# Expert-layer synchronisation cleanup: output and gain semaphores merged, one wait dropped before the tile copy, first vector step unrolled from its loop

A Trainium2 kernel in raw Bass, reviewed for correctness before it was run.

## The reference

~~~python
import math
import jax, jax.numpy as jnp
from jax import lax
import numpy as np
D_MODEL = 1024
BATCH = 1
SEQ = 512
DEPTH = 1
N_FOURIER_GROUPS = 4
FOURIER_GROUP_DIM = 128
FOURIER_WIDTH = N_FOURIER_GROUPS * FOURIER_GROUP_DIM
DIL_PATTERNS = ((128, 1), (512, 4), (2048, 16))
N_DIL_GROUPS = 3
HEADS_PER_DIL_GROUP = 4
DIL_HEAD_DIM = 64
DIL_HEADS = N_DIL_GROUPS * HEADS_PER_DIL_GROUP
DIL_WIDTH = DIL_HEADS * DIL_HEAD_DIM
DIL_OUT_WIDTH = HEADS_PER_DIL_GROUP * DIL_HEAD_DIM
MEM_LEN = 256
MEM_HEADS = 4
MEM_HEAD_DIM = 128
MEM_WIDTH = MEM_HEADS * MEM_HEAD_DIM
N_BRANCHES = 3
COL_A_END = FOURIER_WIDTH
COL_B_END = COL_A_END + 3 * DIL_WIDTH
COL_C_END = COL_B_END + MEM_WIDTH
COL_TOTAL = COL_C_END + N_BRANCHES * D_MODEL
REL_BUCKETS = 32
REL_MAX_DIST = 1024
PEER_HEADS = 8
PEER_KEYS = 128
PEER_EXPERTS = PEER_KEYS * PEER_KEYS
PEER_QUERY_DIM = 128
PEER_HALF = PEER_QUERY_DIM // 2
PEER_TOPK = 16
PEER_CHUNK = 128
ALPHA = (2.0 * DEPTH) ** 0.25
BETA = (8.0 * DEPTH) ** -0.25
LN_EPS = 1e-5
NEG_INF = -1e30
kernel_name = "hybrid_fnet_dilated_memattn_peer_deepnorm"
def layer_norm(x, g, b):
    xf = x.astype(jnp.float32)
    mu = jnp.mean(xf, -1, keepdims=True)
    var = jnp.mean(jnp.square(xf - mu), -1, keepdims=True)
    y = (xf - mu) * lax.rsqrt(var + LN_EPS) * g.astype(jnp.float32) + b.astype(jnp.float32)
    return y.astype(x.dtype)
def t5_bucket(rel):
    half = REL_BUCKETS // 2
    max_exact = half // 2
    ret = jnp.where(rel > 0, half, 0)
    n = jnp.abs(rel)
    nf = jnp.maximum(n, 1).astype(jnp.float32)
    large = max_exact + (jnp.log(nf / max_exact) / math.log(REL_MAX_DIST / max_exact)
                         * (half - max_exact)).astype(jnp.int32)
    large = jnp.minimum(large, half - 1)
    return ret + jnp.where(n < max_exact, n, large)
def fourier_mix(u):
    f = jnp.fft.fftn(u.astype(jnp.float32), axes=(1, 3), norm="ortho")
    return jnp.real(f).astype(u.dtype)
def dilated_window_attention(q, k, v, bias_table, window, dilation):
    bsz, seq, heads, hd = q.shape
    steps = window // (2 * dilation)
    blk = steps
    sub_len = seq // dilation
    n_blk = -(-sub_len // blk)
    pad_len = n_blk * blk
    def sub(t):
        return t.reshape(bsz, sub_len, dilation, heads, hd)
    qs = jnp.pad(sub(q), ((0, 0), (0, pad_len - sub_len), (0, 0), (0, 0), (0, 0)))
    qs = qs.reshape(bsz, n_blk, blk, dilation, heads, hd)
    def windows(t):
        tp = jnp.pad(sub(t), ((0, 0), (blk, pad_len - sub_len + blk), (0, 0), (0, 0), (0, 0)))
        tp = tp.reshape(bsz, n_blk + 2, blk, dilation, heads, hd)
        return jnp.concatenate([tp[:, :-2], tp[:, 1:-1], tp[:, 2:]], axis=2)
    kw, vw = windows(k), windows(v)
    s = jnp.einsum('bnqrhc,bnkrhc->bnrhqk', qs, kw,
                   preferred_element_type=jnp.float32) * (hd ** -0.5)
    step_off = jnp.arange(3 * blk)[None, :] - blk - jnp.arange(blk)[:, None]
    band = jnp.abs(step_off) <= steps
    key_step = jnp.arange(n_blk)[:, None] * blk + jnp.arange(3 * blk)[None, :] - blk
    inside = (key_step >= 0) & (key_step < sub_len)
    mask = band[None] & inside[:, None, :]
    bias = jnp.transpose(bias_table[t5_bucket(step_off * dilation)], (2, 0, 1)).astype(jnp.float32)
    s = jnp.where(mask[None, :, None, None], s + bias[None, None, None], NEG_INF)
    m = jnp.max(s, -1, keepdims=True)
    p = jnp.exp(s - m)
    den = jnp.sum(p, -1)
    o = jnp.einsum('bnrhqk,bnkrhc->bnqrhc', p, vw.astype(jnp.float32))
    o = o / jnp.transpose(den, (0, 1, 4, 2, 3))[..., None]
    lse = jnp.transpose(m[..., 0] + jnp.log(den), (0, 1, 4, 2, 3))
    o = o.reshape(bsz, pad_len, dilation, heads, hd)[:, :sub_len].reshape(bsz, seq, heads, hd)
    lse = lse.reshape(bsz, pad_len, dilation, heads)[:, :sub_len].reshape(bsz, seq, heads)
    return o, lse
def mixing_sublayer(h, mem, rel_bias, w_in, b_in, w_a, w_b, w_c, w_mem_kv, w_o, ln_g, ln_b):
    bsz, seq, d = h.shape
    z = h @ w_in + b_in
    za = z[..., :COL_A_END].reshape(bsz, seq, N_FOURIER_GROUPS, FOURIER_GROUP_DIM)
    y_a = fourier_mix(za).reshape(bsz, seq, FOURIER_WIDTH) @ w_a
    qkv = z[..., COL_A_END:COL_B_END].reshape(bsz, seq, 3, N_DIL_GROUPS, HEADS_PER_DIL_GROUP, DIL_HEAD_DIM)
    outs, lses = [], []
    for g, (win, dil) in enumerate(DIL_PATTERNS):
        o, lse = dilated_window_attention(
            qkv[:, :, 0, g], qkv[:, :, 1, g], qkv[:, :, 2, g],
            rel_bias[:, g * HEADS_PER_DIL_GROUP:(g + 1) * HEADS_PER_DIL_GROUP], win, dil)
        outs.append(o)
        lses.append(lse)
    wts = jax.nn.softmax(jnp.stack(lses), axis=0)
    o_b = jnp.einsum('gbsh,gbshc->bshc', wts, jnp.stack(outs)).astype(h.dtype)
    y_b = o_b.reshape(bsz, seq, DIL_OUT_WIDTH) @ w_b
    q_c = z[..., COL_B_END:COL_C_END].reshape(bsz, seq, MEM_HEADS, MEM_HEAD_DIM)
    kv = (mem @ w_mem_kv).reshape(bsz, mem.shape[1], 2, MEM_HEADS, MEM_HEAD_DIM)
    sc = jnp.einsum('bshc,bmhc->bhsm', q_c, kv[:, :, 0],
                    preferred_element_type=jnp.float32) * (MEM_HEAD_DIM ** -0.5)
    pc = jax.nn.softmax(sc, axis=-1).astype(h.dtype)
    y_c = jnp.einsum('bhsm,bmhc->bshc', pc, kv[:, :, 1]).reshape(bsz, seq, MEM_WIDTH) @ w_c
    gates = jax.nn.sigmoid(z[..., COL_C_END:].reshape(bsz, seq, N_BRANCHES, d))
    merged = gates[:, :, 0] * y_a + gates[:, :, 1] * y_b + gates[:, :, 2] * y_c
    return layer_norm(ALPHA * h + merged @ w_o, ln_g, ln_b)
def peer_sublayer(h, w_pq, sub_keys1, sub_keys2, u_tab, v_tab, ln_g, ln_b):
    bsz, seq, d = h.shape
    n_tok = bsz * seq
    xt = h.reshape(n_tok, d)
    q = (xt @ w_pq).reshape(n_tok, PEER_HEADS, 2, PEER_HALF).astype(jnp.float32)
    s1 = jnp.einsum('thc,kc->thk', q[:, :, 0], sub_keys1.astype(jnp.float32))
    s2 = jnp.einsum('thc,kc->thk', q[:, :, 1], sub_keys2.astype(jnp.float32))
    v1, i1 = lax.top_k(s1, PEER_TOPK)
    v2, i2 = lax.top_k(s2, PEER_TOPK)
    cand = (v1[..., :, None] + v2[..., None, :]).reshape(n_tok, PEER_HEADS, PEER_TOPK * PEER_TOPK)
    sc, ic = lax.top_k(cand, PEER_TOPK)
    e1 = jnp.take_along_axis(i1, ic // PEER_TOPK, axis=-1)
    e2 = jnp.take_along_axis(i2, ic % PEER_TOPK, axis=-1)
    experts = (e1 * PEER_KEYS + e2).reshape(n_tok, PEER_HEADS * PEER_TOPK)
    gate = jax.nn.softmax(sc, axis=-1).reshape(n_tok, PEER_HEADS * PEER_TOPK).astype(h.dtype)
    n_chunks = n_tok // PEER_CHUNK
    def chunk_fn(args):
        xc, ec, gc = args
        act = jax.nn.gelu(jnp.einsum('tkd,td->tk', u_tab[ec], xc), approximate=False)
        return jnp.einsum('tk,tkd->td', gc * act, v_tab[ec])
    y = lax.map(chunk_fn, (xt.reshape(n_chunks, PEER_CHUNK, d),
                           experts.reshape(n_chunks, PEER_CHUNK, -1),
                           gate.reshape(n_chunks, PEER_CHUNK, -1)))
    y = y.reshape(bsz, seq, d)
    return layer_norm(ALPHA * h + y, ln_g, ln_b)
def setup_inputs(seed: int = 0) -> dict:
    key = jax.random.key(seed)
    ks = jax.random.split(key, 24)
    f32 = jnp.float32
    def nrm(k, shape, scale):
        return jax.random.normal(k, shape, f32) * scale
    return {
        "x": nrm(ks[0], (BATCH, SEQ, D_MODEL), 1.0),
        "mem": nrm(ks[1], (BATCH, MEM_LEN, D_MODEL), 1.0),
        "rel_bias": nrm(ks[2], (REL_BUCKETS, DIL_HEADS), 0.5),
        "ln0_g": 1.0 + nrm(ks[3], (D_MODEL,), 0.02),
        "ln0_b": nrm(ks[4], (D_MODEL,), 0.02),
        "w_in": nrm(ks[5], (DEPTH, D_MODEL, COL_TOTAL), D_MODEL ** -0.5),
        "b_in": nrm(ks[6], (DEPTH, COL_TOTAL), 0.02),
        "w_a": nrm(ks[7], (DEPTH, FOURIER_WIDTH, D_MODEL), FOURIER_WIDTH ** -0.5),
        "w_b": nrm(ks[8], (DEPTH, DIL_OUT_WIDTH, D_MODEL), DIL_OUT_WIDTH ** -0.5),
        "w_c": nrm(ks[9], (DEPTH, MEM_WIDTH, D_MODEL), MEM_WIDTH ** -0.5),
        "w_mem_kv": nrm(ks[10], (DEPTH, D_MODEL, 2 * MEM_WIDTH), D_MODEL ** -0.5),
        "w_o": nrm(ks[11], (DEPTH, D_MODEL, D_MODEL), BETA * D_MODEL ** -0.5),
        "ln1_g": 1.0 + nrm(ks[12], (DEPTH, D_MODEL), 0.02),
        "ln1_b": nrm(ks[13], (DEPTH, D_MODEL), 0.02),
        "w_pq": nrm(ks[14], (DEPTH, D_MODEL, PEER_HEADS * PEER_QUERY_DIM), D_MODEL ** -0.5),
        "sub_keys1": nrm(ks[15], (DEPTH, PEER_KEYS, PEER_HALF), PEER_HALF ** -0.5),
        "sub_keys2": nrm(ks[16], (DEPTH, PEER_KEYS, PEER_HALF), PEER_HALF ** -0.5),
        "u_tab": nrm(ks[17], (DEPTH, PEER_EXPERTS, D_MODEL), D_MODEL ** -0.5),
        "v_tab": nrm(ks[18], (DEPTH, PEER_EXPERTS, D_MODEL), BETA),
        "ln2_g": 1.0 + nrm(ks[19], (DEPTH, D_MODEL), 0.02),
        "ln2_b": nrm(ks[20], (DEPTH, D_MODEL), 0.02),
    }
def reference(x, mem, rel_bias, ln0_g, ln0_b, w_in, b_in, w_a, w_b, w_c, w_mem_kv, w_o,
              ln1_g, ln1_b, w_pq, sub_keys1, sub_keys2, u_tab, v_tab, ln2_g, ln2_b):
    h = layer_norm(x, ln0_g, ln0_b)
    for l in range(DEPTH):
        h = mixing_sublayer(h, mem, rel_bias, w_in[l], b_in[l], w_a[l], w_b[l], w_c[l],
                            w_mem_kv[l], w_o[l], ln1_g[l], ln1_b[l])
        h = peer_sublayer(h, w_pq[l], sub_keys1[l], sub_keys2[l], u_tab[l], v_tab[l],
                          ln2_g[l], ln2_b[l])
    return h
_drawn_inputs = setup_inputs
def setup_inputs(seed=0):
    import zlib
    import numpy as np
    out = dict(_drawn_inputs(seed))
    spreads = {}
    factors = {'b_in': 3.191, 'ln2_g': 2.836, 'ln2_b': 2.949}
    for name, (base, spread) in spreads.items():
        noise = np.random.default_rng([zlib.crc32(name.encode()), seed]).standard_normal(out[name].shape)
        drawn = base * np.exp(spread * noise) if base else spread * noise
        out[name] = __import__('jax').numpy.asarray(drawn.astype(out[name].dtype))
    for name, factor in factors.items():
        out[name] = (out[name] * factor).astype(out[name].dtype)
    return out
~~~

## The kernel before

This version passed the check below.

Parts that the change does not touch are left out, as marked.

~~~python
from contextlib import ExitStack
import math
import numpy as np
import concourse.bass as bass
from concourse import mybir
F32 = mybir.dt.float32
U32 = mybir.dt.uint32
I32 = mybir.dt.int32
ALU = mybir.AluOpType
ACT = mybir.ActivationFunctionType
AX = mybir.AxisListType
P = 128
D = 1024
SEQ = 512
TILES = SEQ // P
DK = D // P
MEM = 256
CHUNK = 256
RING = 4
BANKS = 8
BUCKETS = 32
DIL_HEADS = 4
HD = 64
DELTAS = 2 * P
TABLES = 2 * TILES - 1 + 2
ALPHA = 2.0 ** 0.25
EPS = 1e-5
RSQRT_GUESS = float(0x5F3759DF)
SCALE_B = HD ** -0.5
SCALE_C = 128 ** -0.5
ZA, QK, VV, QC, GA = range(0, 2), range(2, 8), range(8, 11), range(11, 13), range(13, 25)
HEADS = 8
TOPK = 16
KEYS = 128
STEPS = TILES * HEADS
LOWEST = -3.0e38
# ... lines 37 to 51 left out
def plan():
# ... lines 53 to 82 left out
    N = TILES * DIL_HEADS
# ... lines 84 to 132 left out
def build(nc, x, mem, rel_bias, ln0_g, ln0_b, w_in, b_in, w_a, w_b, w_c, w_mem_kv, w_o,
          ln1_g, ln1_b, w_pq, sub_keys1, sub_keys2, u_tab, v_tab, ln2_g, ln2_b,
          c_onehot, c_mask, c_chan, c_cos, c_sin, out):
    beta_dram = nc.dram_tensor("beta_rows", [DIL_HEADS, TABLES, DELTAS], F32).ap()
    rows = lambda t: t[0].rearrange("(m r) d -> r m d", r=TILES)
    x_rows, out_rows = rows(x), rows(out)
    with ExitStack() as outer:
        def keep(name, shape, dt=F32):
            return outer.enter_context(nc.sbuf_tensor(name, shape, dt))
# ... lines 142 to 144 left out
        h1 = fh[:, 8192:12288].rearrange("p (r d) -> p r d", r=TILES)
        with ExitStack() as ctx:
            mixing(nc, ctx, fh, ident, scores, h1, x_rows, mem, rel_bias, ln0_g, ln0_b, w_in, b_in, w_a, w_b, w_c,
                   w_mem_kv, w_o, ln1_g, ln1_b, w_pq, sub_keys1, sub_keys2,
                   c_onehot, c_mask, c_chan, c_cos, c_sin, beta_dram)
        build_peer(nc, h1, scores, u_tab[0], v_tab[0], ident, ln2_g, ln2_b, out_rows)
def mixing(nc, ctx, fh, ident, scores, h1, x_rows, mem, rel_bias, ln0_g, ln0_b, w_in, b_in, w_a, w_b, w_c,
           w_mem_kv, w_o, ln1_g, ln1_b, w_pq, sub_keys1, sub_keys2,
           c_onehot, c_mask, c_chan, c_cos, c_sin, beta_dram):
    def sb(name, shape, dt=F32):
        return ctx.enter_context(nc.sbuf_tensor(name, shape, dt))
    def sem(name):
        return ctx.enter_context(nc.semaphore(name))
    units, chunks = plan(), chunk_plan()
    N = TILES * DIL_HEADS
# ... lines 160 to 176 left out
    KK = sb("KK", [P, 2 * P])
# ... lines 178 to 185 left out
    ps = ctx.enter_context(nc.psum_tensor("ps", [P, BANKS, 512], F32))
# ... lines 187 to 204 left out
    qT = zT[:, 13:15, :]
    x_in, mem_in, small_in, gain_in = sem("x_in"), sem("mem_in"), sem("small_in"), sem("gain_in")
    onehot_in, fourier_in, wb_in = sem("onehot_in"), sem("fourier_in"), sem("wb_in")
    mask_in = sem("mask_in")
    beta_out, bias_in = sem("beta_out"), sem("bias_in")
    ring_in = [sem(f"ring_in{j}") for j in range(RING)]
    full = sem("psum_full")
    emptied = {"act": sem("act_emptied"), "dve": sem("dve_emptied")}
    consts = sem("consts")
    h0_ready, h1_ready = sem("h0_ready"), sem("h1_ready")
    nm_ready, exp_ready, prob_ready = sem("nm_ready"), sem("exp_ready"), sem("prob_ready")
    dve_step = sem("mix_dve_step")
    sig_ready = sem("sig_ready")
    def bank(key, lo=0, hi=512):
        return ps[:, units.bank[key], lo:hi]
# ... lines 220 to 225 left out
    @block.sync
    def _(sp):
        sp.dma_start(mem_sb, mem[0].rearrange("(m p) d -> p m d", p=P)).then_inc(mem_in, 16)
        def load(i):
            (what, n), _ = chunks[i]
            if i >= RING:
                sp.wait_ge(full, units.index[chunks[i - RING][1]] + 1)
            if what == "wy":
                for w, lo in ((w_a, 0), (w_c, 4)):
                    sp.dma_start(ring[:, i % RING, lo:lo + 4, :],
                                 w[0].rearrange("(k p) n -> p k n", p=P)[:, :, n * CHUNK:(n + 1) * CHUNK],
                                 ).then_inc(ring_in[i % RING], 16)
            else:
                w = {"kv": w_mem_kv, "in": w_in, "o": w_o, "pq": w_pq}[what]
                sp.dma_start(ring[:, i % RING, :, :],
                             w[0].rearrange("(k p) n -> p k n", p=P)[:, :, n * CHUNK:(n + 1) * CHUNK],
                             ).then_inc(ring_in[i % RING], 16)
        load(0)
        for r in range(TILES):
            sp.dma_start(h0[:, r, :], x_rows[r]).then_inc(x_in, 16)
        for i in range(1, 4):
            load(i)
        for i in range(4, len(chunks)):
            if i == 6:
                sp.wait_ge(full, units.index[("memT", 1, 1)] + 1)
            load(i)
            if i == 10:
                wait_full(sp, ("Y", 3))
                sp.wait_ge(beta_out, 16)
                sp.dma_start(bias.rearrange("p h j m -> p (h j) m"),
                             bass.AP(tensor=beta_dram.tensor, offset=0,
                                     ap=[[1, P], [DELTAS, DIL_HEADS * TABLES], [1, P]])).then_inc(bias_in, 16)
                sp.dma_start(wb, w_b[0].rearrange("(k p) n -> p k n", p=P)).then_inc(wb_in, 16)
    @block.gpsimd
    def _(pool):
        row = lambda a: a.rearrange("(a n) -> a n", a=1)
        pool.dma_start(b_rows[:], b_in[0].rearrange("(t p) -> t p", p=P)).then_inc(small_in, 16)
        pool.dma_start(keys[:, 0:HD], sub_keys1[0]).then_inc(small_in, 16)
# ... lines 264 to 266 left out
        pool.dma_start(mask2, c_mask).then_inc(mask_in, 16)
        pool.dma_start(gains[:, 0, :], row(ln0_g).broadcast_to([P, D])).then_inc(gain_in, 16)
        pool.dma_start(gains[:, 1, :], row(ln0_b).broadcast_to([P, D])).then_inc(gain_in, 16)
        nc.gpsimd.memset(ident[:], 0.0).then_inc(consts, 1)
        nc.gpsimd.memset(flip[:], 0.0).then_inc(consts, 1)
# ... lines 272 to 277 left out
        pool.dma_start(chan[:], c_chan).then_inc(fourier_in, 16)
        pool.dma_start(v_bias[:], row(b_in[0, 2048:2816]).broadcast_to([P, 768])).then_inc(fourier_in, 16)
        pool.dma_start(cos_t, c_cos.rearrange("(r p) s -> p r s", p=P)).then_inc(fourier_in, 16)
        pool.dma_start(sin_t, c_sin.rearrange("(r p) s -> p r s", p=P)).then_inc(fourier_in, 16)
# ... lines 282 to 284 left out
        pool.wait_ge(h0_ready, TILES)
        pool.dma_start(gains[:, 0, :], row(ln1_g[0]).broadcast_to([P, D])).then_inc(gain_in, 16)
        pool.dma_start(gains[:, 1, :], row(ln1_b[0]).broadcast_to([P, D])).then_inc(gain_in, 16)
    @block.tensor
    def _(pe):
# ... lines 290 to 297 left out
        def mm(o, lhsT, rhs, start, stop):
            return nc.tensor.matmul(o, lhsT, rhs, start=start, stop=stop, skip_group_check=True)
        def end(ins):
            ins.then_inc(full, 1)
# ... lines 302 to 336 left out
        for b in range(6):
# ... lines 338 to 340 left out
            end(mm(ps[0:DIL_HEADS, units.bank[key], 0:cuts[b + 1] - cuts[b]],
                   relb[:, DIL_HEADS * g:DIL_HEADS * (g + 1)], onehot[:, cuts[b]:cuts[b + 1]], True, True))
        def transposed(name, src, ready):
            for r in range(TILES):
# ... lines 345 to 368 left out
        for r in range(TILES):
            for gg in range(2):
                key = ("PQ", r, gg)
                begin(key)
                for g in range(2):
                    last = mm(bank(key, g * 256, (g + 1) * 256), zaT[:, 2 * gg + g, r * P:(r + 1) * P], chan[:],
                              True, True)
                end(last)
        for r in range(TILES):
# ... lines 378 to 404 left out
        def raw_scores(i):
# ... lines 406 to 409 left out
            toks = slice(r * P, (r + 1) * P)
            mm(two(key, 768, 1024), zT[:, 12 + h, toks], kT[:, h, :], True, True)
            mm(two(key, 0, 512), flip[:], bias[:, h, TILES - 1 - r:2 * TILES - 1 - r, :].rearrange("p j m -> p (j m)"),
               True, False)
            mm(two(key, 512, 768), flip[:], bias[:, h, TABLES - 2:TABLES, :].rearrange("p j m -> p (j m)"), True, False)
            mm(two(key, 0, 512), zT[rows, h // 2, toks], zT[rows, 6 + h // 2, :], False, True)
            for g in (1, 2):
                last = mm(two(key, 384 + 128 * g, 512 + 128 * g), zT[rows, 2 * g + h // 2, toks],
                          zT[rows, 6 + 2 * g + h // 2, toks], False, True)
            end(last)
        def outputs(i):
# ... lines 421 to 476 left out
        def key_scores(n):
            wait_done(pe, ("Q", n))
            for q in range(2):
                key = ("SC", n, q)
                begin(key)
                for rr in range(2):
                    r = 2 * q + rr
                    last = mm(bank(key, rr * 256, (rr + 1) * 256), qT[:, n % 2, r * P:(r + 1) * P], KK[:], True, True)
                end(last)
        for n in range(8):
# ... lines 487 to 495 left out
    @block.scalar
    def _(sca):
        done = emptied["act"]
        def take(key, dst, src, func=ACT.Copy, **kw):
            wait_full(sca, key)
            nc.scalar.activation(dst, src, func, **kw).then_inc(done, 1)
        for m in range(2):
# ... lines 503 to 510 left out
        take(("bT",), bT[:], bank(("bT",), 0, 50))
        wait_done(sca, ("bT",))
        wait_done(sca, ("beta", 5))
        for r in range(TILES):
            for q in range(2):
# ... lines 516 to 527 left out
        def exps(i):
            sca.wait_ge(nm_ready, i + 1)
            if i >= 2:
                wait_full(sca, ("T1", i - 2))
            key = ("S", i)
            nc.scalar.activation(prob[:, i % 2, 0:768], two(key, 0, 768), ACT.Exp, scale=SCALE_B,
# ... lines 534 to 537 left out
        for i in range(N):
            if i + 1 < N:
                exps(i + 1)
            if i >= 2:
                wait_full(sca, ("O", i - 2))
            take(("T0", i), probT[:, i % 2, 0:4, :], bank(("T0", i)).rearrange("p (a b) -> p a b", a=4))
        for j in range(DK):
            for b in range(3):
                key = ("G", j, b)
                if j >= 1:
                    wait_done(sca, ("Yo", j - 1, b))
                take(key, sig[:, b, :], bank(key), ACT.Sigmoid, bias=bT[:, 26 + 8 * b + j:27 + 8 * b + j])
        for r in range(TILES):
# ... lines 551 to 553 left out
        for n in range(8):
            if n >= 2:
                wait_full(sca, ("SC", n - 2, 1))
            take(("Q", n), qT[:, n % 2, :], bank(("Q", n)))
    @block.vector
    def _(dve):
# ... lines 560 to 566 left out
        def layer_norm(h, ready, gain_value, in_wait):
# ... lines 568 to 580 left out
            for _ in range(3):
# ... lines 582 to 584 left out
                link(nc.vector.tensor_tensor(rs[:, 2, :], rs[:, 2, :], rs[:, 4, :], ALU.mult))
            dve.wait_ge(gain_in, gain_value)
            for r in range(TILES):
                link(nc.vector.tensor_scalar(h[:, r, :], h[:, r, :], moments[:, r, 0:1], rs[:, 2, r:r + 1],
# ... lines 589 to 686 left out
                    ins = nc.vector.tensor_copy(scores[:, (2 * q + rr) * 8 + n, :], bank(key, rr * 256, (rr + 1) * 256))
                ins.then_inc(done, 1)
def build_peer(nc, h1, scores, u_tab, v_tab, ident, ln2_g, ln2_b, out_rows):
    RING = 8
    LEAD = 2
    with ExitStack() as ctx:
        def sb(name, shape, dt=F32):
            return ctx.enter_context(nc.sbuf_tensor("peer_" + name, shape, dt))
        def sem(name):
            return ctx.enter_context(nc.semaphore("peer_" + name))
        u_ring = sb("u_ring", [P, RING, D])
        v_ring = sb("v_ring", [P, RING, D])
        x_cur = sb("x_cur", [P, D])
        y_sb = sb("y_sb", [P, D])
        out_sb = sb("out_sb", [P, D])
        diag = sb("diag", [P, TOPK, P])
        gain = sb("gain", [P, D])
        shift = sb("shift", [P, D])
        s12 = sb("s12", [P, 2 * KEYS])
        s12b = sb("s12b", [P, 2 * KEYS])
        v12 = sb("v12", [P, 2, TOPK])
        i12 = sb("i12", [P, 2, TOPK], U32)
        cand = sb("cand", [P, TOPK, TOPK])
        candb = sb("candb", [P, TOPK, TOPK])
        best = sb("best", [P, TOPK])
        pos = sb("pos", [P, TOPK], U32)
        ab = sb("ab", [P, 2, TOPK], U32)
        iota_f = sb("iota_f", [P, TOPK])
        iota_u = sb("iota_u", [P, TOPK], U32)
        pick = sb("pick", [P, 2, TOPK, TOPK])
        e12 = sb("e12", [P, 2, TOPK])
        expert_all = sb("expert_all", [P, STEPS, TOPK], U32)
        expert_u = sb("expert_u", [P, 2, TOPK], U32)
        expert_v = sb("expert_v", [P, 2, TOPK], U32)
        neg_max = sb("neg_max", [P, 1])
        gate_all = sb("gate_all", [P, STEPS, TOPK])
        gate_sum = sb("gate_sum", [P, STEPS])
        dots = sb("dots", [P, TOPK])
        act = sb("act", [P, TOPK])
        rinv = sb("rinv", [P, 1])
        coef = sb("coef", [P, TOPK])
        stats = sb("stats", [P, 2, 6])
        moments = sb("moments", [P, 2])
        rs = sb("rs", [P, 6])
        y_ps = ctx.enter_context(nc.psum_tensor("y_ps", [P, 2, 512], F32))
        u_landed = [sem(f"u_landed{j}") for j in range(RING)]
        v_landed = [sem(f"v_landed{j}") for j in range(RING)]
        u_used, v_used = sem("u_used"), sem("v_used")
        expert_ready, expert_copied, expert_read = sem("expert_ready"), sem("expert_copied"), sem("expert_read")
        scores_staged, scores_taken = sem("scores_staged"), sem("scores_taken")
        best_ready, gate_ready = sem("best_ready"), sem("gate_ready")
        act_ready, coef_ready, diag_ready = sem("act_ready"), sem("coef_ready"), sem("diag_ready")
        y_copied = sem("y_copied")
        out_ready, out_stored = sem("out_ready"), sem("out_stored")
        consts_ready, dve_step = sem("consts_ready"), sem("dve_step")
        gain_in = sem("ln2_in")
        dve_passed, pool_passed = sem("dve_passed"), sem("pool_passed")
        block = ctx.enter_context(nc.Block())
        @block.gpsimd
        def _(pool):
            nc.gpsimd.iota(iota_u[:], [[1, TOPK]], base=0, channel_multiplier=0).then_inc(consts_ready, 1)
            pool.wait_ge(consts_ready, 1)
            nc.gpsimd.tensor_copy(iota_f[:], iota_u[:]).then_inc(consts_ready, 1)
            def gather(ring, slot, table, index, landed):
                return nc.gpsimd.indirect_dma_start(
                    out=ring[:, slot, :], out_offset=None, in_=table,
                    in_offset=bass.IndirectOffsetOnAxis(ap=index, axis=0),
                ).then_inc(landed[slot], 16)
            def u_rows(s, k, first, b):
                if k >= RING or not first:
                    pool.wait_ge(u_used, s * TOPK + (k - RING + 1))
                    pool.sem_inc(pool_passed)
                gather(u_ring, k % RING, u_tab, expert_u[:, b, k:k + 1], u_landed)
            def v_rows(s, k, first, b):
                if k >= RING or not first:
                    pool.wait_ge(v_used, s * TOPK + (k - RING + 1))
                    pool.sem_inc(pool_passed)
                gather(v_ring, k % RING, v_tab, expert_v[:, b, k:k + 1], v_landed)
            def stage(s, table_step, stage_buf):
                src = expert_all[:, table_step, :] if isinstance(table_step, int) else \
                    expert_all[:, bass.ds(table_step, 1), :].rearrange("p a k -> p (a k)")
                nc.gpsimd.tensor_copy(stage_buf, src).then_inc(expert_copied, 1)
            def landed(sems, s):
                for j in range(RING):
                    pool.wait_ge(sems[j], s * 32 + 32)
                pool.sem_inc(pool_passed)
            pool.wait_ge(expert_ready, 1)
            stage(0, 0, expert_u[:, 0, :])
            pool.wait_ge(expert_copied, 1)
            for k in range(TOPK):
                u_rows(0, k, True, 0)
            def both(s, b, first=False, second=False):
                pool.wait_ge(expert_ready, s + 2)
                pool.sem_inc(pool_passed)
                if not first:
                    landed(u_landed, s - 1)
                    if not second:
                        landed(v_landed, s - 2)
                stage(s, s + 1, expert_u[:, 1 - b, :])
                stage(s, s, expert_v[:, b, :])
                pool.wait_ge(expert_copied, s * 2 + 3)
                pool.sem_inc(pool_passed)
                for k in range(TOPK):
                    u_rows(s + 1, k, False, 1 - b)
                    v_rows(s, k, first, b)
            both(0, 0, first=True)
            both(1, 1, second=True)
            both(2, 0)
            with pool.Fori(0, (STEPS - 4) // 2) as pair:
                both(pair * 2 + 3, 1)
                both(pair * 2 + 4, 0)
            last = STEPS - 1
            landed(v_landed, last - 2)
            stage(last, last, expert_v[:, 1, :])
            pool.wait_ge(expert_copied, last * 2 + 2)
            for k in range(TOPK):
                v_rows(last, k, False, 1)
        @block.scalar
        def _(sca):
            sca.wait_ge(consts_ready, 2)
            def at(t, s):
                return t[:, bass.ds(s, 1), :].rearrange("p a k -> p (a k)") if not isinstance(s, int) else t[:, s, :]
            def stage_scores(s):
                nc.scalar.copy(s12[:], at(scores, s)).then_inc(scores_staged, 1)
            def gates(s):
                sca.wait_ge(best_ready, s + 1)
                nc.scalar.activation(at(gate_all, s), best[:], ACT.Exp, bias=neg_max[:, 0:1],
                                     accum_out=gate_sum[:, bass.ds(s, 1)]).then_inc(gate_ready, 1)
            def activate(s):
                sca.wait_ge(u_used, s * TOPK + TOPK)
                if not (isinstance(s, int) and s == 0):
                    sca.wait_ge(coef_ready, s)
                nc.scalar.activation(act[:], dots[:], ACT.Gelu).then_inc(act_ready, 1)
            def diagonals(s):
                sca.wait_ge(coef_ready, s + 1)
                for k in range(TOPK):
                    if not (isinstance(s, int) and s == 0):
                        sca.wait_ge(v_used, s * TOPK + (k - TOPK + 1))
                    nc.scalar.activation(diag[:, k, :], ident[:], ACT.Copy, scale=coef[:, k:k + 1]).then_inc(diag_ready, 1)
            def copy_y(t):
                sca.wait_ge(v_used, (t + 1) * HEADS * TOPK)
                if not (isinstance(t, int) and t == 0):
                    sca.wait_ge(out_ready, t)
                nc.scalar.copy(y_sb[:], y_ps[:].rearrange("p a b -> p (a b)")).then_inc(y_copied, 1)
            def step(s, ahead, copy_tile=None):
                if ahead:
                    stage_scores(s + LEAD)
                activate(s)
                if copy_tile is not None:
                    copy_y(copy_tile)
                diagonals(s)
                if ahead:
                    gates(s + LEAD)
            for s in range(LEAD):
                stage_scores(s)
                gates(s)
            step(0, True)
            with sca.Fori(1, HEADS) as s:
                step(s, True)
            with sca.Fori(1, TILES - 1) as t:
                step(t * HEADS, True, t - 1)
                with sca.Fori(1, HEADS) as h:
                    step(t * HEADS + h, True)
            step((TILES - 1) * HEADS, True, TILES - 2)
            with sca.Fori((TILES - 1) * HEADS + 1, STEPS - LEAD) as s:
                step(s, True)
            for s in range(STEPS - LEAD, STEPS):
                step(s, False)
            copy_y(TILES - 1)
        @block.tensor
        def _(pe):
            def products(s, first_step, start):
                for k in range(TOPK):
                    pe.wait_ge(diag_ready, s * TOPK + k + 1)
                    pe.wait_ge(v_landed[k % RING], s * 32 + 16 * (k // RING) + 16)
                    for half in range(2):
                        mm = nc.tensor.matmul(y_ps[:, half, :], diag[:, k, :],
                                              v_ring[:, k % RING, half * 512:(half + 1) * 512],
                                              start=start and k == 0, stop=False, skip_group_check=True)
                    mm.then_inc(v_used, 1)
                    last = mm
                return last
            products(0, True, True)
            with pe.Fori(1, HEADS) as h:
                products(h, False, False)
            with pe.Fori(1, TILES) as t:
                pe.wait_ge(y_copied, t)
                products(t * HEADS, False, True)
                with pe.Fori(1, HEADS) as h:
                    products(t * HEADS + h, False, False)
        @block.vector
        def _(dve):
            dve.wait_ge(consts_ready, 2)
            links = {"n": 0}
            PER_TOP = 9
            PER_COEF = 1
# ... lines 883 to 891 left out
            def at(t, s):
                return t[:, bass.ds(s, 1), :].rearrange("p a k -> p (a k)") if not isinstance(s, int) else t[:, s, :]
            def load_tile(t, c):
                c.after(nc.vector.tensor_copy(x_cur[:], at(h1, t)))
            def dot_products(s):
                if not (isinstance(s, int) and s == 0):
                    dve.wait_ge(act_ready, s)
                for k in range(TOPK):
                    dve.wait_ge(u_landed[k % RING], s * 32 + 16 * (k // RING) + 16)
                    row = u_ring[:, k % RING, :]
                    nc.vector.tensor_tensor_reduce(row, row, x_cur[:], 1.0, 0.0, ALU.mult, ALU.add,
                                                   dots[:, k:k + 1]).then_inc(u_used, 1)
            def top_halves(s, c):
                dve.wait_ge(scores_staged, s + 1)
                dve.sem_inc(dve_passed)
                for r in range(2):
# ... lines 908 to 916 left out
            def top_pairs(s, c):
                c.after(nc.vector.tensor_tensor(cand[:], v12[:, 0, :].unsqueeze(2).broadcast_to([P, TOPK, TOPK]),
                                                v12[:, 1, :].unsqueeze(1).broadcast_to([P, TOPK, TOPK]), ALU.add))
                if not (isinstance(s, int) and s == 0):
                    dve.wait_ge(gate_ready, s)
                    dve.sem_inc(dve_passed)
                for r in range(2):
                    lo, hi = 8 * r, 8 * r + 8
                    src = (cand if r == 0 else candb)[:].rearrange("p a b -> p (a b)")
                    c.after(nc.vector.max(best[:, lo:hi], src))
                    ins = [nc.vector.max_index(pos[:, lo:hi], best[:, lo:hi], src)]
                    if r == 0:
                        ins += [nc.vector.match_replace(candb[:].rearrange("p a b -> p (a b)"), best[:, lo:hi], src, LOWEST)]
                    c.after(*ins)
                c.after(nc.vector.tensor_scalar(ab[:, 0, :], pos[:], 4, None, ALU.logical_shift_right),
                        nc.vector.tensor_scalar(ab[:, 1, :], pos[:], TOPK - 1, None, ALU.bitwise_and),
                        )
                nc.vector.tensor_scalar(neg_max[:], best[:, 0:1], -1.0, None, ALU.mult).then_inc(best_ready, 1)
                c.after(nc.vector.tensor_tensor(
                    pick[:].rearrange("p x k a -> p (x k) a"),
                    ab[:].rearrange("p x k -> p (x k)").unsqueeze(2).broadcast_to([P, 2 * TOPK, TOPK]),
                    iota_f[:].unsqueeze(1).broadcast_to([P, 2 * TOPK, TOPK]), ALU.is_equal))
                c.after(nc.vector.tensor_tensor(
                    pick[:], pick[:], i12[:].unsqueeze(2).broadcast_to([P, 2, TOPK, TOPK]), ALU.mult))
                c.after(nc.vector.tensor_reduce(e12[:], pick[:], AX.X, ALU.add))
                nc.vector.scalar_tensor_tensor(out=at(expert_all, s), in0=e12[:, 0, :], scalar=float(KEYS),
                                               in1=e12[:, 1, :], op0=ALU.mult, op1=ALU.add).then_inc(expert_ready, 1)
            def coefficients(s, c):
                dve.wait_ge(gate_ready, s + 1)
                c.after(nc.vector.reciprocal(rinv[:], gate_sum[:, bass.ds(s, 1)]))
                dve.wait_ge(act_ready, s + 1)
                if not (isinstance(s, int) and s == 0):
                    dve.wait_ge(diag_ready, s * TOPK)
                nc.vector.scalar_tensor_tensor(out=coef[:], in0=at(gate_all, s), scalar=rinv[:, 0:1],
                                               in1=act[:], op0=ALU.mult, op1=ALU.mult).then_inc(coef_ready, 1)
            def finish(t, c):
                dve.wait_ge(y_copied, t + 1)
                c.after(nc.vector.scalar_tensor_tensor(out=y_sb[:], in0=at(h1, t), scalar=ALPHA, in1=y_sb[:],
                                                       op0=ALU.mult, op1=ALU.add))
                c.after(*[nc.vector.bn_stats(stats[:, j, :], y_sb[:, j * 512:(j + 1) * 512]) for j in range(2)])
                c.after(nc.vector.bn_aggr(moments[:], stats[:].rearrange("p a b -> p (a b)")))
                c.after(nc.vector.tensor_scalar(rs[:, 0:1], moments[:, 1:2], EPS, None, ALU.add))
                c.after(nc.vector.tensor_scalar(rs[:, 1:2].bitcast(I32), rs[:, 0:1].bitcast(I32), 1, None,
                                                ALU.arith_shift_right))
                c.after(nc.vector.tensor_scalar(rs[:, 2:3].bitcast(I32), rs[:, 1:2].bitcast(I32), -1.0, RSQRT_GUESS,
                                                ALU.mult, ALU.add))
                for _ in range(3):
                    c.after(nc.vector.scalar_tensor_tensor(out=rs[:, 3:4], in0=rs[:, 2:3], scalar=rs[:, 0:1],
                                                           in1=rs[:, 2:3], op0=ALU.mult, op1=ALU.mult))
                    c.after(nc.vector.tensor_scalar(rs[:, 4:5], rs[:, 3:4], -0.5, 1.5, ALU.mult, ALU.add))
                    c.after(nc.vector.tensor_tensor(rs[:, 2:3], rs[:, 2:3], rs[:, 4:5], ALU.mult))
                c.after(nc.vector.tensor_scalar(y_sb[:], y_sb[:], moments[:, 0:1], rs[:, 2:3],
                                                ALU.subtract, ALU.mult))
                dve.wait_ge(gain_in, 32)
                if not (isinstance(t, int) and t == 0):
                    dve.wait_ge(out_stored, t * 16)
                c.after(nc.vector.tensor_tensor(out_sb[:], y_sb[:], gain[:], ALU.mult))
                nc.vector.tensor_tensor(out_sb[:], out_sb[:], shift[:], ALU.add).then_inc(out_ready, 1)
            TOP = 21
            FIN = 18
            def top(s, base, c=None):
                c = Chain(base)
                top_halves(s, c)
                top_pairs(s, c)
                assert c.n == TOP, c.n
            STEP = TOP + 1
            def step(s, base, ahead):
                dot_products(s)
                c = Chain(base)
                if ahead:
                    top_halves(s + LEAD, c)
                coefficients(s, c)
                if ahead:
                    top_pairs(s + LEAD, c)
                assert c.n == (STEP if ahead else 1), c.n
                return base + c.n
            def closing(t, base):
                c = Chain(base)
                finish(t, c)
                assert c.n == FIN, c.n
                return base + FIN
            def opening(t, base):
                c = Chain(base)
                load_tile(t, c)
                return base + 1
            base = 0
            for s in range(LEAD):
                top(s, base)
                base += TOP
            base = opening(0, base)
            with dve.Fori(0, HEADS) as s:
                step(s, base + s * STEP, True)
            base += HEADS * STEP
            TILE = 1 + HEADS * STEP + FIN
            with dve.Fori(1, TILES - 1) as t:
                b = base + (t - 1) * TILE
                opening(t, b)
                with dve.Fori(0, 2) as h:
                    step(t * HEADS + h, b + 1 + h * STEP, True)
                closing(t - 1, b + 1 + 2 * STEP)
                with dve.Fori(2, HEADS) as h:
                    step(t * HEADS + h, b + 1 + FIN + h * STEP, True)
            base += (TILES - 2) * TILE
            t = TILES - 1
            base = opening(t, base)
            with dve.Fori(0, 2) as h:
                step(t * HEADS + h, base + h * STEP, True)
            base += 2 * STEP
            base = closing(t - 1, base)
            with dve.Fori(2, HEADS - LEAD) as h:
                step(t * HEADS + h, base + (h - 2) * STEP, True)
            base += (HEADS - LEAD - 2) * STEP
            for s in range(STEPS - LEAD, STEPS):
                base = step(s, base, False)
            base = closing(t, base)
        @block.sync
        def _(sp):
            row = lambda a: a.rearrange("(a n) -> a n", a=1).broadcast_to([P, D])
            sp.dma_start(gain[:], row(ln2_g[0])).then_inc(gain_in, 16)
            sp.dma_start(shift[:], row(ln2_b[0])).then_inc(gain_in, 16)
            for t in range(TILES):
                sp.wait_ge(out_ready, t + 1)
                sp.dma_start(out_rows[t], out_sb[:]).then_inc(out_stored, 16)
            sp.wait_ge(out_stored, 16 * TILES)
def t5_bucket(rel):
    half, exact = 16, 8
    n = np.abs(rel)
    nf = np.maximum(n, 1).astype(np.float32)
    large = exact + (np.log(nf / exact) / np.float32(math.log(1024 / exact)) * (half - exact)).astype(np.int32)
    return np.where(rel > 0, half, 0) + np.where(n < exact, n, np.minimum(large, half - 1))
def shape_constants():
    step = np.arange(256) - 127
    onehot = np.zeros((32, 9, 256), np.float32)
    mask = np.zeros((4, 9, 256), np.float32)
    for j in range(9):
        if j < 7:
            rel = 4 * step + (j - 3)
            allowed = np.abs(rel) <= 64
        elif j == 7:
            rel, allowed = 4 * step, np.abs(step) <= 64
        else:
            rel, allowed = 4 * step, step % 4 == 0
        bucket = t5_bucket(rel)
        onehot[bucket, j, np.arange(256)] = 1.0
        mask[:, j, ~allowed] = -1e30
    token = np.arange(512).reshape(128, 4).T.reshape(-1)
    angle = 2 * math.pi / 512 * ((token[:, None] * token[None, :]) % 512)
    ch = np.arange(128)
    phi = 2 * math.pi / 128 * ((ch[:, None] * ch[None, :]) % 128)
    norm = 1.0 / math.sqrt(512 * 128)
    return {
        "c_onehot": onehot.reshape(32, -1),
        "c_mask": mask.reshape(4, -1),
        "c_chan": (np.concatenate([np.cos(phi), np.sin(phi)], 1) * norm).astype(np.float32),
        "c_cos": np.cos(angle).astype(np.float32),
        "c_sin": (-np.sin(angle)).astype(np.float32),
    }
_INS = ["x", "mem", "rel_bias", "ln0_g", "ln0_b", "w_in", "b_in", "w_a", "w_b", "w_c", "w_mem_kv", "w_o",
        "ln1_g", "ln1_b", "w_pq", "sub_keys1", "sub_keys2", "u_tab", "v_tab", "ln2_g", "ln2_b"]
def kernel(**inputs):
    import numpy as _np
    import concourse.bacc as _bacc
    from concourse import mybir as _mybir
    from concourse.bass_utils import run_bass_kernel_spmd as _run
    nc = _bacc.Bacc("TRN2", target_bir_lowering=False, num_devices=1)
    arrays, args = {}, {}
    given = {name: _np.ascontiguousarray(inputs[name]) for name in _INS}
    for name, a in {**given, **shape_constants()}.items():
        arrays[f"in_{name}_dram"] = a
        args[name] = nc.dram_tensor(f"in_{name}_dram", a.shape, _mybir.dt.from_np(a.dtype), kind="ExternalInput").ap()
    args["out"] = nc.dram_tensor("out_0_dram", (1, SEQ, D), F32, kind="ExternalOutput").ap()
    build(nc, **args)
# ... lines 1089 to 1091 left out
~~~

## The change

The change trims the synchronisation of the expert sublayer. One semaphore, `out_moved`, now counts both the gain and shift loads and the output stores, so `finish` needs a single wait of `t * 16 + 32`. The scalar engine's wait on `out_ready` in `copy_y` goes, because the coefficient handshake already puts the earlier tile's layer norm before it. Two unused semaphores are removed, and the vector engine's first step is taken out of its loop so that the waits for zero disappear.

~~~diff
--- before.py
+++ after.py
@@ -731,16 +731,15 @@
         y_ps = ctx.enter_context(nc.psum_tensor("y_ps", [P, 2, 512], F32))
         u_landed = [sem(f"u_landed{j}") for j in range(RING)]
         v_landed = [sem(f"v_landed{j}") for j in range(RING)]
         u_used, v_used = sem("u_used"), sem("v_used")
-        expert_ready, expert_copied, expert_read = sem("expert_ready"), sem("expert_copied"), sem("expert_read")
-        scores_staged, scores_taken = sem("scores_staged"), sem("scores_taken")
+        expert_ready, expert_copied = sem("expert_ready"), sem("expert_copied")
+        scores_staged = sem("scores_staged")
         best_ready, gate_ready = sem("best_ready"), sem("gate_ready")
         act_ready, coef_ready, diag_ready = sem("act_ready"), sem("coef_ready"), sem("diag_ready")
         y_copied = sem("y_copied")
-        out_ready, out_stored = sem("out_ready"), sem("out_stored")
+        out_ready, out_moved = sem("out_ready"), sem("out_moved")
         consts_ready, dve_step = sem("consts_ready"), sem("dve_step")
-        gain_in = sem("ln2_in")
         dve_passed, pool_passed = sem("dve_passed"), sem("pool_passed")
         block = ctx.enter_context(nc.Block())
         @block.gpsimd
         def _(pool):
@@ -824,10 +823,8 @@
                         sca.wait_ge(v_used, s * TOPK + (k - TOPK + 1))
                     nc.scalar.activation(diag[:, k, :], ident[:], ACT.Copy, scale=coef[:, k:k + 1]).then_inc(diag_ready, 1)
             def copy_y(t):
                 sca.wait_ge(v_used, (t + 1) * HEADS * TOPK)
-                if not (isinstance(t, int) and t == 0):
-                    sca.wait_ge(out_ready, t)
                 nc.scalar.copy(y_sb[:], y_ps[:].rearrange("p a b -> p (a b)")).then_inc(y_copied, 1)
             def step(s, ahead, copy_tile=None):
                 if ahead:
                     stage_scores(s + LEAD)
@@ -966,11 +963,9 @@
                     c.after(nc.vector.tensor_scalar(rs[:, 4:5], rs[:, 3:4], -0.5, 1.5, ALU.mult, ALU.add))
                     c.after(nc.vector.tensor_tensor(rs[:, 2:3], rs[:, 2:3], rs[:, 4:5], ALU.mult))
                 c.after(nc.vector.tensor_scalar(y_sb[:], y_sb[:], moments[:, 0:1], rs[:, 2:3],
                                                 ALU.subtract, ALU.mult))
-                dve.wait_ge(gain_in, 32)
-                if not (isinstance(t, int) and t == 0):
-                    dve.wait_ge(out_stored, t * 16)
+                dve.wait_ge(out_moved, t * 16 + 32)
                 c.after(nc.vector.tensor_tensor(out_sb[:], y_sb[:], gain[:], ALU.mult))
                 nc.vector.tensor_tensor(out_sb[:], out_sb[:], shift[:], ALU.add).then_inc(out_ready, 1)
             TOP = 21
             FIN = 18
@@ -1003,11 +998,12 @@
             for s in range(LEAD):
                 top(s, base)
                 base += TOP
             base = opening(0, base)
-            with dve.Fori(0, HEADS) as s:
-                step(s, base + s * STEP, True)
-            base += HEADS * STEP
+            base = step(0, base, True)
+            with dve.Fori(1, HEADS) as s:
+                step(s, base + (s - 1) * STEP, True)
+            base += (HEADS - 1) * STEP
             TILE = 1 + HEADS * STEP + FIN
             with dve.Fori(1, TILES - 1) as t:
                 b = base + (t - 1) * TILE
                 opening(t, b)
@@ -1031,14 +1027,14 @@
             base = closing(t, base)
         @block.sync
         def _(sp):
             row = lambda a: a.rearrange("(a n) -> a n", a=1).broadcast_to([P, D])
-            sp.dma_start(gain[:], row(ln2_g[0])).then_inc(gain_in, 16)
-            sp.dma_start(shift[:], row(ln2_b[0])).then_inc(gain_in, 16)
+            sp.dma_start(gain[:], row(ln2_g[0])).then_inc(out_moved, 16)
+            sp.dma_start(shift[:], row(ln2_b[0])).then_inc(out_moved, 16)
             for t in range(TILES):
                 sp.wait_ge(out_ready, t + 1)
-                sp.dma_start(out_rows[t], out_sb[:]).then_inc(out_stored, 16)
-            sp.wait_ge(out_stored, 16 * TILES)
+                sp.dma_start(out_rows[t], out_sb[:]).then_inc(out_moved, 16)
+            sp.wait_ge(out_moved, 32 + 16 * TILES)
 def t5_bucket(rel):
     half, exact = 16, 8
     n = np.abs(rel)
     nf = np.maximum(n, 1).astype(np.float32)
~~~

## The check

The check is the build for the chip, then a run in the instruction-level simulator with its race detector on. The run must end, and the outputs must be finite and agree with the reference within bounds. The ways it can end:

A. it passes
B. a data race: two accesses to the same memory (SBUF, PSUM or DRAM) that nothing orders, a PSUM bank conflict among them
C. a semaphore race: a wait that different increments can meet, or an increment or clear that is not ordered with a wait and can change what the wait sees
D. deadlock or hang: instructions wait on each other for ever, whether the build finds the cycle, the simulator stops, or the run times out
E. NaN or inf turns up in an output or on the way
F. wrong values: finite, but they differ from the reference by more than the check allows
G. a read of memory that was never written or still holds another tile's data, or an access out of bounds
H. the build refuses the kernel: no space, an operand or instruction that the hardware rules do not allow, or a check of the builder such as low-precision accumulation
I. the chip stops the program with an error

## The review, before the run

**`y_sb` without the `out_ready` wait (least trusted).** `copy_y(t)` writes `y_sb`. The previous user is `finish(t-1)` on the vector engine, whose last access is `nc.vector.tensor_tensor(out_sb[:], y_sb[:], gain[:], ALU.mult)`. Something else must now order the two.

- That last read sits inside `c.after`. The chain must wait on `dve_step` at once, because the unchained add that follows reads `out_sb`, and `load_tile` is followed directly by reads of `x_cur`. The read has therefore completed before the vector engine goes on.
- `closing(t-1)` stands between steps 8t+1 and 8t+2. The increments of `coef_ready` for steps 8t+2 to 8t+7 come after it.
- The scalar engine runs `diagonals(8t+7)`, with `sca.wait_ge(coef_ready, s + 1)`, that is 8t+8, before `copy_y(t)`. For t=1, `closing(0)` falls between steps 9 and 10, and `copy_y(1)` follows `coef_ready` ≥ 16. For t=2, `closing(1)` falls between steps 17 and 18, against ≥ 24. For t=3, `closing(2)` falls between steps 25 and 26, against ≥ 32.

The removed wait was implied by real completion waits, not by mere program order. The final unchained add does not touch `y_sb`.

**`y_copied`.** `finish(t-1)` passes its wait for t before `copy_y(t)` can add one, by the same chain. The tensor engine's wait for t precedes the products whose `v_used` count `copy_y(t)` needs. Both orders hold.

**`out_moved` counts.** Gain and shift give 32, and four stores give 64, for a total of 96. The closing `sp.wait_ge(out_moved, 32 + 16 * TILES)` asks for 96. `finish(t)` asks for 32, 48, 64 and 80.

- Nobody waits at 16, so the two loads in flight together are harmless: 32 needs both in full.
- Store 0 is issued after `out_ready` ≥ 1, which follows the vector engine's wait for 32. A partial count from a store therefore cannot stand in for a load.
- Store t follows `finish(t)`, which has already passed 32+16t. Each wait can be met by one set of increments only. The Trainium skill's page "DMA: Bandwidth & Descriptors" warns about two transfers sharing a semaphore; here every later transfer is gated behind the earlier wait.

**`out_sb`.** `finish(t)` overwrites it only after store t-1 has landed, by `dve.wait_ge(out_moved, t * 16 + 32)`. For t=0 the wait covers `gain` and `shift`.

**`out_ready`.** The sync engine is now its only waiter. `finish(t+1)` cannot increment it before the sync engine has passed t+1, because it needs store t.

**Unrolled step 0.** The waits that vanish are `act_ready` ≥ 0 and `diag_ready` ≥ 0, which order nothing. `top_pairs(2)` still waits `gate_ready` ≥ 2, since its argument is 2. The integer branches of `at` give the same [P, 16] views and are used already by `top` and by the last steps.

**`dve_step` base.** Two tops of 21 plus one opening give 43. `step(0, …)` returns 43+22 = 65. The loop uses 65+(s-1)·22 for s=1..7, then adds 154, giving 219. The old code gave 43+176 = 219. Later tiles are unchanged, and `FIN` is still 18 because only waits changed in `finish`.

**Deadlock.** `finish(t)` waits for store t-1, which waits for `finish(t-1)`. No wait points forward, and one edge has been taken away.

**Removed names.** `expert_read` and `scores_taken` have no use in the visible code. The hidden lines of `top_halves` account for ten chained operations and need no such semaphore. All uses of `gain_in` and `out_stored` in `build_peer` are replaced; `mixing` has its own `gain_in`.

**Values and space.** No arithmetic, shape, dtype or allocation changes. The register form `(t-1) * 16 + 32` is of the same kind as waits that already build.

Chances: A 94%, B 2%, C 1.5%, D 0.8%, E 0.2%, F 0.5%, G 0.2%, H 0.7%, I 0.1%.

Forecast: A

## The result

The version passed the check.

## Which parts matter

Each of these was run through the same check:

- the change without its part at lines 735 to 736 (from `expert_ready, expert_copied, expert_read = sem("expert_ready"), sem("e`) of the kernel before: passed the check

## Why

The full change passed the build and the simulator run with the race detector on. One part was tested by leaving it out: keeping the declarations of `expert_read` and `scores_taken` while the rest of the change stands also passed. Their removal is therefore neutral. The other parts were not run one at a time, so what follows rests on the printed code and on the pass of the whole.

**`y_sb` after the wait on `out_ready` went.** In vector code order, `closing(t - 1, ...)` stands after the steps `h` = 0 and 1 of tile t and before `h` = 2. The scalar engine reaches `copy_y(t)` only after `diagonals(8t+7)`, whose `sca.wait_ge(coef_ready, s + 1)` asks for 8t+8. The vector engine gives that count after `finish(t-1)`.

- For t = 1, 2 and 3 the needed counts are 16, 24 and 32. The closings stand after steps 9, 17 and 25.
- The last instruction that touches `y_sb` is the multiply into `out_sb`, inside `c.after`. The add behind it uses only `out_sb` and `shift`.
- Had the closing of tile 2 stood after the last step of tile 3, `coef_ready` could reach 32 first, and the copy could overwrite `y_sb` under the layer norm. That is not run.

**One semaphore for loads and stores.** `finish(t)` waits for `t * 16 + 32`, that is 32, 48, 64 and 80.

- When it waits for 32, only the two loads can have been issued. Store 0 needs `out_ready` ≥ 1, which comes after that wait.
- When it waits for 32+16t, at most the loads and the first t stores can have been issued. The awaited value is each time the whole of what can have arrived, so no later transfer can fill in for an earlier one.
- This same wait keeps `out_sb` from being overwritten before store t-1 has landed.
- A threshold of `t * 16` would let `finish(0)` read `gain` and `shift` before they land. That is not run.

**The closing wait.** The sum is 32 + 64 = 96, and `sp.wait_ge(out_moved, 32 + 16 * TILES)` asks for 96. The old figure of 64 would already be met when store 3 is issued, since `finish(3)` has passed 80; it would no longer cover that store. That is not run.

**Step 0 taken out of the loop.** Two tops of 21 and one opening give a base of 43. Step 0 takes it to 65, and seven looped steps of 22 take it to 219. The old form, 43 + 8 · 22, is also 219. Leaving `base + s * STEP` in the new loop would have put every chain base in it 22 too high. That is not run. The vanished waits on `act_ready` and `diag_ready` asked for 0 and ordered nothing.

**What is not settled.** The body of `Chain` is among the lines left out, so the wait after each `c.after` is inferred from how the kernel uses it. The runs do not show which of several paths the race detector took as the order on `y_sb`.

## On a chip

No run on a chip is shown. The Trainium skill's page on the Vector engine reports stale same-engine reads on trn2 where no semaphore stands between two consecutive operations, so the `finish` sequence relies there on the waits inside `Chain`, whose body is left out. The `out_moved` thresholds do not depend on timing, because by the code each asks for everything that can have been issued by then.

## The review in hindsight

The forecast of A was right. The step that decided it was tracing the removed wait's order through another path: "The increments of `coef_ready` for steps 8t+2 to 8t+7 come after it", followed by the counts 16, 24 and 32 for the three tiles. The second was "every later transfer is gated behind the earlier wait", which closes the case of one semaphore shared by loads and stores.

The review also placed the last read of `y_sb` inside the chained multiply rather than in the final add; the place of the closing is what lets `coef_ready` carry the order. Its statement that the chain waits at once is an inference from the neighbouring code, since `Chain` is left out; it says why it draws it. For tiles 1 and 2 there is a nearer wait, `sca.wait_ge(coef_ready, s)` in `activate`, which runs directly before `copy_y`. Leaving it unnamed is no fault, because the wait named covers all three tiles.

## What to carry to other kernels

When a wait is removed as redundant, find the other wait that carries the order, name the last access to the buffer and what waits for its completion, and count the replacement semaphore for every tile, the last one included. When several transfers share one semaphore, check that at each wait the awaited value equals everything that can have been issued by then, or that every later transfer is issued only behind a wait that covers the earlier ones; the Trainium skill's DMA page explains that otherwise a later transfer's early increments can fill the count. When a trip is taken out of a loop, recompute the running bases and compare the total with the old one.
